# A change to a kernel

A Trainium2 kernel in raw Bass. Each change is traced through the code before it is run; then its result is given, and at the end why.

## The inputs

From the reference program:

~~~python
D_MODEL = 1024
BATCH = 1
SEQ = 512
DEPTH = 2
N_BRANCH = 4
BRANCH_WIDTH = D_MODEL // 2
POOL_WINDOWS = (2, 4, 8, 16)
POOL_GROUPS = len(POOL_WINDOWS)
POOL_GROUP_DIM = BRANCH_WIDTH // POOL_GROUPS
HGRN_HEAD_DIM = 128
HGRN_HEADS = BRANCH_WIDTH // HGRN_HEAD_DIM
HGRN_CHUNK = 64
GMLP_CHUNK = 128
GMLP_GROUPS = 4
GMLP_GROUP_DIM = BRANCH_WIDTH // GMLP_GROUPS
FOX_HEAD_DIM = 128
FOX_HEADS = BRANCH_WIDTH // FOX_HEAD_DIM
FOX_BLOCK = 128
N_IN = BRANCH_WIDTH * (1 + 4 + 2 + 3) + FOX_HEADS
PEER_HEADS = 8
PEER_N_KEYS = 128
PEER_N_EXPERTS = PEER_N_KEYS * PEER_N_KEYS
PEER_TOPK = 16
PEER_QUERY_DIM = 256
PEER_HALF = PEER_QUERY_DIM // 2
PEER_BLOCK = 128
ALPHA = (2.0 * DEPTH) ** 0.25
BETA = (8.0 * DEPTH) ** -0.25
LN_EPS = 1e-5
RMS_EPS = 1e-6
NEG_BIG = -1e30
kernel_name = "hybrid_pool_hgrn2_gmlp_fox_peer_deepnorm"
_drawn_inputs = setup_inputs
def setup_inputs(seed: int = 0) -> dict:
    key = jax.random.key(seed)
    ks = jax.random.split(key, 24)
    f32 = jnp.float32
    L, D, W = DEPTH, D_MODEL, BRANCH_WIDTH
    def nrm(k, shape, scale):
        return jax.random.normal(k, shape, f32) * scale
    return {
        "x": nrm(ks[0], (BATCH, SEQ, D), 1.0),
        "w_in": nrm(ks[1], (L, D, N_IN), D ** -0.5),
        "b_fox_f": nrm(ks[2], (L, FOX_HEADS), 0.1),
        "pool_w": nrm(ks[3], (L, POOL_GROUPS, POOL_GROUP_DIM, POOL_GROUP_DIM), POOL_GROUP_DIM ** -0.5),
        "pool_scale": 1.0 + nrm(ks[4], (L, W), 0.02),
        "hgrn_lb_logits": nrm(ks[5], (L, W), 0.1),
        "hgrn_norm_g": 1.0 + nrm(ks[6], (L, HGRN_HEAD_DIM), 0.02),
        "gmlp_ln_g": 1.0 + nrm(ks[7], (L, W), 0.02),
        "gmlp_ln_b": nrm(ks[8], (L, W), 0.02),
        "gmlp_ws": nrm(ks[9], (L, GMLP_GROUPS, GMLP_CHUNK, GMLP_CHUNK), 0.02),
        "gmlp_bs": 1.0 + nrm(ks[10], (L, GMLP_GROUPS, GMLP_CHUNK), 0.01),
        "w_gate": nrm(ks[11], (L, D, N_BRANCH * D), D ** -0.5),
        "b_gate": nrm(ks[12], (L, N_BRANCH * D), 0.02),
        "w_branch": nrm(ks[13], (L, N_BRANCH, W, D), BETA * W ** -0.5),
        "w_out": nrm(ks[14], (L, D, D), BETA * D ** -0.5),
        "ln1_g": 1.0 + nrm(ks[15], (L, D), 0.02),
        "ln1_b": nrm(ks[16], (L, D), 0.02),
        "peer_wq": nrm(ks[17], (L, D, PEER_HEADS * PEER_QUERY_DIM), D ** -0.5),
        "peer_keys": nrm(ks[18], (L, 2, PEER_HEADS, PEER_N_KEYS, PEER_HALF), PEER_HALF ** -0.5),
        "peer_u": nrm(ks[19], (L, PEER_N_EXPERTS, D), D ** -0.5),
        "peer_v": nrm(ks[20], (L, PEER_N_EXPERTS, D), BETA),
        "ln2_g": 1.0 + nrm(ks[21], (L, D), 0.02),
        "ln2_b": nrm(ks[22], (L, D), 0.02),
    }
def setup_inputs(seed=0):
    import zlib
    import numpy as np
    out = dict(_drawn_inputs(seed))
    spreads = {}
    factors = {'b_fox_f': 3.092,
     'pool_scale': 3.573,
     'hgrn_lb_logits': 8.0,
     'hgrn_norm_g': 4.133,
     'gmlp_ln_g': 29.332,
     'gmlp_ln_b': 29.96,
     'gmlp_bs': 14.59,
     'b_gate': 4.354}
    for name, (base, spread) in spreads.items():
        noise = np.random.default_rng([zlib.crc32(name.encode()), seed]).standard_normal(out[name].shape)
        drawn = base * np.exp(spread * noise) if base else spread * noise
        out[name] = __import__('jax').numpy.asarray(drawn.astype(out[name].dtype))
    for name, factor in factors.items():
        out[name] = (out[name] * factor).astype(out[name].dtype)
    return out
~~~

## The kernel

This version passes the check below. Parts that the changes do not touch are left out, as marked.

~~~python
import math
from contextlib import ExitStack
import concourse.bass as bass
from concourse import mybir
F32 = mybir.dt.float32
F32R = mybir.dt.float32r
U32 = mybir.dt.uint32
U16 = mybir.dt.uint16
BF16 = mybir.dt.bfloat16
ALU = mybir.AluOpType
ACT = mybir.ActivationFunctionType
AX = mybir.AxisListType.X
ds = bass.ds
P = 128
D_MODEL = 1024
SEQ = 512
DEPTH = 2
KT = D_MODEL // P
# ... lines 19 to 24 left out
PAIRS = PEER_HEADS * TOPK
N_LISTS = 2 * PEER_HEADS
# ... lines 27 to 33 left out
FORGET_ROWS = (0, 32, 64, 96)
DIAG = 8
EC = 4
NG = P // EC
FAR = P
TD = SEQ - FAR
DT = TD // P
TB = 32
NTB = TD // TB
# ... lines 43 to 46 left out
NG_AHEAD = AHEAD_ROUTE + AHEAD_SPREAD
NG_FULL = NG - NG_AHEAD
GATES_EARLY = 6
GATES_AHEAD = 16
# ... lines 51 to 59 stand in the diff
N_HI, N_HG, N_GV, N_FV = range(4)
W_IN_ORDER = (0, 1, 5, 7, 2, 8, 3, 4, 6, 9)
def make_link(eng, sem, start=0):
    done = [0]
# ... lines 64 to 71 left out
def matmul_split(nc, out, lhsT, rhs, first, last):
    (lh, ll), (rh, rl) = lhsT, rhs
    nc.tensor.matmul(out, lh, rl, start=first, stop=False)
# ... lines 75 to 80 left out
def build_program(nc, a):
    with ExitStack() as whole:
# ... lines 83 to 94 left out
        sem = Signals()
        layers_seen = {}
        def sb(ctx, name, shape, dt=F32, side="left"):
            n = layers_seen[name] = layers_seen.get(name, -1) + 1
            return ctx.enter_context(nc.sbuf_tensor(f"{name}_{n}" if n else name, shape, dt, side=side))
        bank = [whole.enter_context(nc.psum_tensor(f"bank{i}", [P, 512], F32)) for i in range(8)]
# ... lines 101 to 107 left out
        ident = sb(whole, "ident", [P, P])
        iota_row = sb(whole, "iota_row", [P, P])
# ... lines 110 to 188 left out
        class Norm:
# ... lines 190 to 197 left out
            def tokens(self, t):
# ... lines 199 to 202 left out
            def moments(self, dve, link, t, add, before=lambda half: None):
                s, V = self.s, nc.vector
                tok = self.tokens(t)
                for half in range(2):
                    part = tok[:, half * 512:(half + 1) * 512]
# ... lines 208 to 214 left out
            def scale(self, dve, link, t):
                s, V = self.s, nc.vector
                tok = self.tokens(t)
# ... lines 218 to 241 left out
            def low(self, dve, t):
                for half in range(2):
                    part = (slice(None), slice(4 * half, 4 * half + 4), slice(t * P, (t + 1) * P))
# ... lines 245 to 250 left out
        def enter_stage(layer, projT, projN, ffT, peer_before, load_next, first_block, carried, gate0_raw, gate0, signals):
            n_T, n_N = 3, 2
            n_pairs = n_T + n_N
            with ExitStack() as ctx:
# ... lines 255 to 262 left out
                parts = [early[:, D_MODEL * i:D_MODEL * j].rearrange("p (t d) -> p t d", d=D_MODEL) for i, j in ((0, DT), (DT + 2, DT + 4))]
# ... lines 264 to 279 left out
                with nc.Block() as block:
                    @block.sync
                    def _(sp):
# ... lines 283 to 326 left out
                    def _(pe):
# ... lines 328 to 335 left out
                        def first(t, b):
                            tok = slice(t * P, (t + 1) * P)
# ... lines 338 to 407 left out
                    def _(act):
# ... lines 409 to 452 left out
                    def _(dve):
# ... lines 454 to 458 left out
                        def low(j, b):
# ... lines 460 to 508 left out
                    def _(pool):
                        if layer == 0:
                            constants(nc, pool, None, None, once, lbl, lb_work, lb_exp)
                        else:
                            pool.dma_reset()
                            peer_before.clear(pool)
        def query_stage(layer, merged, early, keys, mixed, qT, load_next, raw, wo_in):
            with ExitStack() as ctx:
# ... lines 517 to 522 left out
                rows = [keys[:, 8 * i:8 * i + 8, :].rearrange("p l n -> p (l n)") for i in range(2)]
# ... lines 524 to 530 left out
                with nc.Block() as block:
                    @block.sync
                    def _(sp):
                        sp.dma_start(x_far[:], x_dram[:, 0]).then_inc(x_in, 16)
                        for j in range(2, 4):
                            sp.wait_ge(wo_low, 2 * j - 2)
                            sp.dma_start(wo_raw[:, j % 2 * 2:j % 2 * 2 + 2, :], a["w_out"][layer, :, 2 * j:2 * j + 2, :]).then_inc(wo_in[j], 16)
                        sp.dma_start(early[:, 0:DT, :], x_dram[:, 1:]).then_inc(x_in, 16)
                        sp.dma_start(norm.g_row, a["ln1_g"][layer].partition_broadcast(P)).then_inc(s["rows_in"], 16)
                        sp.dma_start(norm.b_row, a["ln1_b"][layer].partition_broadcast(P)).then_inc(s["rows_in"], 16)
                        def load(n):
                            for r in range(2):
                                if n == 0:
                                    sp.wait_ge(wo_low, 6 + 2 * r)
                                else:
                                    sp.wait_ge(w_low, 2 * n + r - 1)
                                sp.dma_start(wq_raw[:, r], a["peer_wq"][layer, n][:, 4 * r:4 * r + 4, :]).then_inc(loaded[r], 16)
                        def store(t):
                            sp.wait_ge(s["x_ready"], t + 1)
                            sp.dma_start(a["x_mid"][:, t - 1], norm.tokens(t)).then_inc(s["x_out"], 16)
                        load(0)
                        store(1)
                        load(1)
                        store(2)
                        store(3)
                        load(2)
                        load(3)
                        sp.wait_ge(s["x_out"], 16 * DT)
                        load_next(sp)
                    @block.tensor
                    def _(pe):
# ... lines 562 to 575 left out
                        def out_projection(t, part):
                            for k in range(part * KT // 2, (part + 1) * KT // 2):
                                for half in range(2):
                                    tok, cols = slice(t * P, (t + 1) * P), slice(half * 512, (half + 1) * 512)
                                    mm = matmul_split(nc, bank[2 * t + half][:], (mh[:, k, tok], ml[:, k, tok]),
                                                      (wo_h[:, k, cols], wo_l[:, k, cols]), k == 0, k == KT - 1)
                            mm.then_inc(s["sum_ready"] if part else wo_half, 1)
# ... lines 583 to 585 left out
                        def half_tokens(n, part):
                            b, cols, tok = n // 4, slice(n % 4 * P, (n % 4 + 1) * P), slice(part * 2 * P, (part + 1) * 2 * P)
                            pe.wait_ge(s["low_done"], 4 * part + 4 if part else max(4, n + 1))
# ... lines 589 to 620 left out
                    def keep(eng, copy, i, b, parity):
                        for n in range(4 * b + parity, 4 * b + 4, 2):
                            eng.wait_ge(mm_done, 8 * i + n + 1)
                            copy(qT[:, 2 * i + b, n % 4, :], bank[n][:]).then_inc(kept[parity], 1)
                    @block.scalar
                    def _(act):
                        def copy(o, i):
                            return nc.scalar.activation(o, i, ACT.Copy)
                        def high(i, b):
# ... lines 630 to 635 left out
                            for r in range(2):
                                act.wait_ge(loaded[r], 32 * i + 16 * b + 16)
                                nc.scalar.activation(wq_h[:, b, 4 * r:4 * r + 4, :], wq_raw[:, r], ACT.Copy).then_inc(w_high, 1)
                        nc.scalar.activation(mh[:, 0, :], merged[:, 0, :], ACT.Copy).then_inc(wo_high, 1)
                        for k in range(1, KT):
                            nc.scalar.activation(mh[:, k, :], merged[:, k, :], ACT.Copy)
                            act.wait_ge(wo_in[k // 2], 16)
                            nc.scalar.activation(wo_h[:, k, :], wo_raw[:, k % 4, :], ACT.Copy).then_inc(wo_high, 1)
# ... lines 644 to 659 left out
                    def _(dve):
# ... lines 661 to 663 left out
                        def low(i, b, parts=range(2)):
# ... lines 665 to 702 left out
        for layer in range(DEPTH):
            with ExitStack() as upper:
# ... lines 705 to 738 left out
                def first_u(stage, group):
                    def load(sp, r):
                        half = slice(EC // 2 * r, EC // 2 * (r + 1))
                        sp.dma_start(ur[:, half], a["peer_u"][layer, group, :, half]).then_inc(peer(f"{stage}_u_in{r}"), 16)
# ... lines 743 to 750 stand in the diff
                        with ExitStack() as until_projected:
                            mixed = sb(until_projected, "mixed", [P, 2, KT, SEQ], F32R)
                        qT = sb(ctx, "qT", [P, 4, 4, SEQ])
                        keys = sb(ctx, "keys", [P, N_LISTS, P])
                        load_u = first_u("rt", NG_FULL)
                        def load_next(sp):
                            sp.dma_start(keys[:], a["peer_keys"][layer]).then_inc(peer("rt_keys_in"), 16)
                            for r in range(2):
                                load_u(sp, r)
                        query_stage(layer, merged, far.rows, keys, mixed, qT, load_next, w_raw, wo_in)
                        projecting.close()
                        uh = sb(kept, "u_high", [P, EC, KT, P], F32R, side="right")
# ... lines 763 to 771 stand in the diff
                    return Norm(ctx, "cl", carried[0], None, *carried[1:])
                experts_stage(nc, a, layer, sb, peer, bank, xh, xl, u, far, storing, sem, closing_norm, first_block, project_sems())
        kept.close()
def merge_stage(nc, a, layer, sb, sem, bank, projT, xh, xl, spare, first_w, first_branch, merged, wo_raw, wo_in, clear_entered):
    KW = KT + WT
    with ExitStack() as ctx:
# ... lines 778 to 830 left out
        with nc.Block() as block:
            @block.sync
            def _(sp):
# ... lines 834 to 863 left out
            def _(pool):
                clear_entered(pool)
            @block.tensor
            def _(pe):
                pe.sem_inc(br_mm, 2)
                for m in range(4):
# ... lines 870 to 872 left out
                    def multiply(n, dt, b):
# ... lines 874 to 909 left out
            def _(act):
                act.sem_inc(gated, 2)
                def split_branch(m, parts=None):
# ... lines 913 to 916 left out
                    for part in parts or [slice(0, WT)]:
                        nc.scalar.activation(brh[:, m % 2, part], projT[:, m, part], ACT.Copy).then_inc(br_high, 1)
                def high(n, b):
# ... lines 920 to 924 left out
                    nc.scalar.activation(wh[:, b, needed(n)], raw_of(n, b), ACT.Copy).then_inc(w_high, 1)
                split_branch(0, [slice(k, k + 1) for k in range(2, WT)])
                nc.scalar.activation(projT[:, T_FQ, WT - 1, :], bank[7][:], ACT.Copy).then_inc(last_head, 1)
                act.wait_ge(bias_in, 16)
                for m in range(4):
                    if m in (0, 2):
                        split_branch(m + 1)
                    def sigmoids(n, dt, b, last=False):
# ... lines 933 to 938 left out
                        nc.scalar.activation(gate[:, b, :], gate[:, b, :] if here else bank[b][:], ACT.Sigmoid, bias=b_gate[:, dt, m:m + 1] if isinstance(dt, int) else b_gate[:, ds(dt, 1), m]).then_inc(gated, 1)
# ... lines 940 to 952 left out
            def _(dve):
                V = nc.vector
                dve.sem_inc(w_low, 2)
                dve.sem_inc(prods, 2)
                dve.sem_inc(added, 2)
# ... lines 958 to 971 left out
                def low(n, b):
# ... lines 973 to 1002 left out
class HiddenAhead:
    def __init__(self, nc, a, layer, ctx, sb, sem, bank, x, u, load_next, stage, first, groups, next_stage):
        self.nc, self.a, self.layer, self.bank, self.x, self.first = nc, a, layer, bank, x, first
        self.ur, self.uh, self.ul = u
        self.load_next, self.groups = load_next, groups
        self.next_in = [sem(f"{next_stage}_u_in{r}") for r in range(2)]
        self.next_high, self.next_low, self.next_mm = (sem(f"{next_stage}_{n}") for n in ("u_high", "u_low", "h_mm"))
        self.hid = sb(ctx, f"ahead{first}_hid", [P, EC, TD])
        self.u_in = [sem(f"{stage}_u_in{r}") for r in range(2)]
        self.h_out = [sem(f"ah{first}_h_out{r}") for r in range(2)]
# ... lines 1013 to 1016 left out
    def load(self, sp, n, r):
        H = EC // 2
        sp.wait_ge(self.u_low, EC * n + H * r + H)
        sp.dma_start(self.ur[:, H * r:H * r + H],
                     self.a["peer_u"][self.layer, NG_FULL + self.first + n, :, H * r:H * r + H]).then_inc(self.u_in[r], 16)
    def store(self, sp, n, r):
        H = EC // 2
        sp.wait_ge(self.h_act, EC * n + H * r + H + 4)
        sp.dma_start(self.a["hidden"][self.first + n, :, H * r:H * r + H], self.hid[:, H * r:H * r + H]).then_inc(self.h_out[r], 16)
# ... lines 1026 to 1041 left out
    def high(self, act, n, c):
        act.wait_ge(self.u_in[c // (EC // 2)], 16 * n + 16)
        act.wait_ge(self.h_mm, EC * n + c + 1)
        self.nc.scalar.activation(self.uh[:, c], self.ur[:, c], ACT.Copy).then_inc(self.u_high, 1)
    def low(self, eng, n, c):
        eng.wait_ge(self.u_high, EC * n + c + 1)
        eng.tensor_tensor(self.ul[:, c], self.ur[:, c], as_f32(self.uh[:, c]), ALU.subtract).then_inc(self.u_low, 1)
    def multiply(self, pe, n, c, part=slice(0, KT)):
        xh, xl = self.x
        if part.start == 0:
            pe.wait_ge(self.h_act, EC * n + c + 1)
            pe.wait_ge(self.u_low, EC * n + c + 5)
        for k in range(part.start, part.stop):
            mm = matmul_split(self.nc, self.bank[4 + c][:, 0:TD], (self.uh[:, c, k, :], self.ul[:, c, k, :]),
                              (xh[:, k, FAR:], xl[:, k, FAR:]), k == 0, k == KT - 1)
        if part.stop == KT:
            mm.then_inc(self.h_mm, 1)
    def high_for_next(self, act, c):
        act.wait_ge(self.next_in[c // (EC // 2)], 16)
        act.wait_ge(self.h_mm, EC * self.groups + c + 1)
        self.nc.scalar.activation(self.uh[:, c], self.ur[:, c], ACT.Copy).then_inc(self.next_high, 1)
    def low_for_next(self, eng, c):
        eng.wait_ge(self.next_high, c + 1)
        eng.tensor_tensor(self.ul[:, c], self.ur[:, c], as_f32(self.uh[:, c]), ALU.subtract).then_inc(self.next_low, 1)
    def multiply_for_next(self, pe, c, part=slice(0, KT)):
        xh, xl = self.x
        if part.start == 0:
            pe.wait_ge(self.h_act, EC * self.groups + c + 1)
            pe.wait_ge(self.next_low, c + 1)
        for k in range(part.start, part.stop):
            mm = matmul_split(self.nc, self.bank[4 + c][:, 0:TD], (self.uh[:, c, k, :], self.ul[:, c, k, :]),
                              (xh[:, k, FAR:], xl[:, k, FAR:]), k == 0, k == KT - 1)
        if part.stop == KT:
            mm.then_inc(self.next_mm, 1)
    def gelu(self, act, n, c):
        act.wait_ge(self.h_mm, EC * n + c + 5)
        act.wait_ge(self.h_out[c // (EC // 2)], 16 * n + 16)
        self.nc.scalar.activation(self.hid[:, c, :], self.bank[4 + c][:, 0:TD], ACT.Gelu_apprx_tanh).then_inc(self.h_act, 1)
class Far:
# ... lines 1081 to 1083 left out
        self.rows = sb(ctx, "far_rows", [P, RING, D_MODEL])
# ... lines 1085 to 1100 left out
    def dot(self, dve, m):
        dve.wait_ge(self.landed[m % RING], 16 * (m // RING) + 16)
        row = self.rows[:, m % RING, :]
        self.nc.vector.tensor_tensor_reduce(out=row, in0=row, in1=self.x[:], scale=1.0, scalar=0.0, op0=ALU.mult, op1=ALU.add,
# ... lines 1105 to 1108 left out
    def weigh(self, dve):
        V = self.nc.vector
        dve.wait_ge(self.used, PAIRS)
        V.tensor_scalar(self.x[:], self.x[:], ALPHA, None, ALU.mult)
        dve.wait_ge(self.acted, 1)
        V.tensor_tensor(self.dots[:], self.dots[:], self.gate[:], ALU.mult).then_inc(self.weighed, 1)
        dve.wait_ge(self.weighed, 1)
    def add(self, dve, m):
        dve.wait_ge(self.landed[m % RING], 16 * (m // RING) + 16)
# ... lines 1118 to 1124 stand in the diff
        sc = sb(ctx, "sc", [P, N_LISTS, P])
        sc2 = sb(ctx, "sc2", [P, N_LISTS, P])
        best = sb(ctx, "best", [P, N_LISTS, K])
# ... lines 1128 to 1130 left out
        found = sb(ctx, "found", [P, 2, K // 2, PAIRS])
# ... lines 1132 to 1137 left out
        row, col = found[:, 0, 0, :], found[:, 1, 0, :]
# ... lines 1139 to 1148 left out
        taken = sem("rt_taken")
        chain = sem("rt_chain")
        ahead = HiddenAhead(nc, a, layer, ctx, sb, sem, bank, x, u, load_next, "rt", 0, AHEAD_ROUTE, "sp")
# ... lines 1152 to 1158 left out
        with nc.Block() as block:
            @block.sync
            def _(sp):
                for r in range(2):
                    sp.sem_inc(ahead.h_out[r], 16)
                ahead.loads_and_stores(sp, AHEAD_ROUTE)
            @block.gpsimd
            def _(pool):
                pool.sem_inc(ahead.u_low, 4)
                for chunk in range(EC * AHEAD_ROUTE):
                    ahead.low(pool, chunk // EC, chunk % EC)
                    if chunk == PER_TILE + 2:
                        for m in range(RING):
                            far.gather(pool, m)
                ahead.low_for_next(pool, 0)
            @block.tensor
            def _(pe):
                def score(t):
                    for j in range(4):
                        pe.wait_ge(sc_ready, 4 * t + j + 1)
                        for q in range(4):
                            n = 4 * j + q
                            mm = nc.tensor.matmul(bank[j][:, q * P:(q + 1) * P], qT[:, n // 4, n % 4, t * P:(t + 1) * P],
                                                  keys[:, n, :], start=True, stop=True)
                        mm.then_inc(scored, 1)
# ... lines 1184 to 1190 stand in the diff
                pe.sem_inc(turned, 3)
                pe.sem_inc(ahead.h_mm, 4)
                pe.wait_ge(keys_in, 16)
                score(0)
                for c in range(LEAD):
                    ahead.multiply(pe, 0, c)
                for t in range(NT - 1):
                    chunks(ahead.multiply, pe, t, 0, 2)
                    score(t + 1)
                    chunks(ahead.multiply, pe, t, 2, TURN_AT)
                    if t > 1:
                        turn(t - 1, 4 * t + 12)
                    chunks(ahead.multiply, pe, t, TURN_AT, PER_TILE)
                chunks(ahead.multiply, pe, NT - 1, 0, TURN_AT)
# ... lines 1205 to 1209 left out
            def _(act):
                def keep_scores(t):
                    act.wait_ge(sc_free, t + 1)
                    for j in range(4):
                        act.wait_ge(scored, 4 * t + j + 1)
                        nc.scalar.activation(sc[:, 4 * j:4 * j + 4, :].rearrange("p q n -> p (q n)"), bank[j][:],
                                             ACT.Copy).then_inc(sc_ready, 1)
# ... lines 1217 to 1222 left out
                def exponentials(t):
                    act.wait_ge(shifted, t + 1)
                    nc.scalar.activation(gate[:], gate[:], ACT.Exp).then_inc(expd, 1)
# ... lines 1226 to 1239 stand in the diff
                    ahead.high(act, 0, c)
                keep_scores(0)
                for c in range(LEAD, EC):
# ... lines 1243 to 1259 left out
            def _(dve):
                V = nc.vector
                link = make_link(dve, chain)
                for t in range(NT):
# ... lines 1264 to 1280 left out
                    pairs = best[:].rearrange("p (h two) k -> p h two k", two=2)
# ... lines 1282 to 1324 left out
                    for b in range(4):
                        half = K >> (b + 1)
                        for side in range(2):
                            mask = bit[:, b, side:side + 1, :].to_broadcast([P, half, PAIRS])
                            if b == 0:
                                ins = V.copy_predicated(found[:, side].rearrange("p j (h k) -> p j h k", k=K),
                                                        mask.rearrange("p j (h k) -> p j h k", k=K),
                                                        lists[:, side, half:].unsqueeze(3).to_broadcast([P, half, H, K]))
                            else:
                                ins = V.copy_predicated(found[:, side, 0:half], mask, found[:, side, half:2 * half])
                        link(ins)
                    if t == 0:
                        link(V.scalar_tensor_tensor(out=rankf[:, 0, :], in0=row, scalar=float(P), in1=col, op0=ALU.mult, op1=ALU.add))
                        V.tensor_scalar(far.index[:], rankf[:, 0, :], float(far.base), None, ALU.add).then_inc(far.indexed, 1)
# ... lines 1339 to 1341 left out
                    weights = gate[:] if t else far.gate[:].rearrange("p (h k) -> p h k", k=K)
                    link(V.tensor_tensor(weights, gate[:], total[:].unsqueeze(2).to_broadcast([P, H, K]), ALU.mult))
                    if t:
# ... lines 1345 to 1371 stand in the diff
        kept = sem("sp_kept")
        stored = [sem(f"sp_stored{b}") for b in range(2)]
        TURNS = TB // STEP
        STEPS = NTB * TURNS
# ... lines 1376 to 1408 stand in the diff
                pairs = [P, STEP, P // 2, 2]
                def by_pairs(v):
                    return v.rearrange("p t (h two) -> p t h two", two=2)
# ... lines 1412 to 1492 stand in the diff
                    act.wait_ge(stored[b], 16 * (n // TURNS // 2) + 16)
                    for g in range(4):
                        act.wait_ge(spread, 4 * n + g + 5)
                        nc.scalar.activation(stage[:, b, :, q * STEP + 4 * g:q * STEP + 4 * g + 4],
                                             bank[g][:].rearrange("p (t c) -> p c t", t=4), ACT.Copy).then_inc(kept, 1)
                        if g == 1 and n + 1 < STEPS:
                            one_hot_rows(n + 1)
                        if g == 2 and n + 1 < CHUNKS:
                            ahead.gelu(act, (n + 1) // EC, (n + 1) % EC)
                act.sem_inc(kept, 4)
                act.sem_inc(stored[0], 16)
                act.sem_inc(stored[1], 16)
                act.sem_inc(ahead.h_act, 4)
                one_hot_rows(0)
                two_ahead(ahead.high, ahead.high_for_next, act, high_at[-1])
                for n in range(STEPS):
                    body(n)
                for c in range(MADE_FIRST, EC):
                    ahead.high_for_next(act, c)
            @block.sync
            def _(sp):
                for r in range(2):
                    sp.sem_inc(ahead.h_out[r], 16)
                for n in range(NTB):
                    b = n % 2
                    for group, r in load_at.get(n, ()):
                        if group < AHEAD_SPREAD:
                            ahead.load(sp, group, r)
                        else:
                            ahead.load_for_next_stage(sp, AHEAD_SPREAD, r)
                    for group, half in store_at.get(n, ()):
                        ahead.store(sp, group, half)
                    if n == NTB - 1:
                        sp.wait_ge(ahead.next_low, 2)
                        load_second(sp, 0)
                    sp.wait_ge(kept, 4 * TURNS * (n + 1) + 4)
                    sp.dma_start(a["gates"][:, :, n], stage[:, b].rearrange("p (g c) t -> p g c t", c=EC)).then_inc(stored[b], 16)
                sp.wait_ge(ahead.next_low, 4)
                load_second(sp, 1)
    return [(stored[b], 16 * (NTB // 2) + 16) for b in range(2)], [(ahead.h_out[b], 16 * AHEAD_SPREAD + 16) for b in range(2)]
def experts_stage(nc, a, layer, sb, sem, bank, xh, xl, u, far, storing, projected, closing_norm, first_block, pj):
    V, A = nc.vector, nc.scalar.activation
    H = EC // 2
    with ExitStack() as ctx:
# ... lines 1537 to 1578 left out
        with nc.Block() as block:
            @block.sync
            def _(sp):
# ... lines 1582 to 1637 left out
                if closes:
                    x_dram = a["out"].rearrange("o (t p) d -> p (o t) d", p=P)
                    for t in range(NT):
                        sp.wait_ge(s["x_ready"], t + 1)
                        sp.dma_start(x_dram[:, t], norm.tokens(t)).then_inc(s["x_out"], 16)
                    sp.wait_ge(s["x_out"], 16 * NT)
                else:
                    sp.wait_ge(s["x_ready"], 1)
                    sp.dma_start(a["x_res"][:, 0], norm.tokens(0)).then_inc(s["x_out"], 16)
# ... lines 1647 to 1650 left out
            def _(pool):
                projected.clear(pool)
                for m in range(RING, 2 * PAIRS):
                    far.gather(pool, m)
            @block.tensor
            def _(pe):
                pe.sem_inc(h_mm, 4)
                pe.sem_inc(y_mm, 4)
# ... lines 1659 to 1667 left out
                def output(n, b, first=False):
                    pe.wait_ge(w_low, EC * n + EC + 4)
                    for r in range(2):
                        pe.wait_ge(v_low, EC * n + 2 * r + 6)
                        for t in range(DT):
                            tok = slice(t * P, (t + 1) * P)
# ... lines 1674 to 1679 left out
                def output_by_tile(n, b):
                    pe.wait_ge(w_low, EC * n + EC + 4)
                    for t in range(DT):
                        tok = slice(t * P, (t + 1) * P)
# ... lines 1684 to 1703 left out
            def _(act):
# ... lines 1705 to 1777 left out
            def _(dve):
# ... lines 1779 to 1803 left out
                rows = iter(range(2 * PAIRS))
# ... lines 1805 to 1853 left out
def mixer_stage(nc, a, layer, sb, sem, merging, gate0, bank, x, spare, projT, projN, ffT, ident, ident_r, lvl_mask, neg_mask, head_sel,
                pool_rc, scan_keep, one_minus_lb, minus_rest, fmax, fsum):
    V = nc.vector
    NL = len(LEVELS)
    with ExitStack() as ctx:
# ... lines 1859 to 1912 left out
        after = ([(("level", i), 2) for i in range(NL + 1)] + [(("keys", 0), 1)] + [(("tile", t), 1) for t in range(NT)]
                 + [(("norm", 0), 2)])
        first_step, at = {}, 0
        for part, count in after:
# ... lines 1917 to 1971 left out
        with nc.Block() as block:
            @block.sync
            def _(sp):
                load_gate(sp, 1)
                load_gate(sp, 2)
                for name, dst, src in (
                        ("bfox", b_fox, a["b_fox_f"][layer]), ("poolw", pool_w, a["pool_w"][layer]),
                        ("pools", pool_scale, a["pool_scale"][layer]),
                        ("lng", lng, a["gmlp_ln_g"][layer]),
                        ("lnb", lnb_row, a["gmlp_ln_b"][layer].partition_broadcast(P)),
                        ("ws", ws, a["gmlp_ws"][layer]), ("normg", norm_g, a["hgrn_norm_g"][layer])):
                    sp.dma_start(dst[:], src).then_inc(params_in[name], 16)
                sp.dma_start(bs_row[:].rearrange("p g t -> p (g t)"),
                             a["gmlp_bs"][layer].partition_broadcast(P)).then_inc(params_in["bs"], 16)
                for n in range(GATES_AHEAD - 2):
                    if n:
                        load_gate(sp, n + 2)
                    sp.wait_ge(gl_ready, n + 1)
                    sp.dma_start(a["gate_logits"][n], gl_kept[:, n % 2, :]).then_inc(gl_out[n % 2], 16)
                sp.wait_ge(gl_low, GATES_AHEAD)
                for b in range(2):
                    sp.dma_start(spare[:].rearrange("p (b k n) -> p b k n", b=2, n=P)[:, b],
                                 a["w_merge"][layer, 0, b, :, KT:]).then_inc(mg_loaded[b], 16)
                for n in range(GATES_AHEAD - 2, GATES_AHEAD):
                    sp.wait_ge(gl_ready, n + 1)
                    sp.dma_start(a["gate_logits"][n], gl_kept[:, n % 2, :]).then_inc(gl_out[n % 2], 16)
                for b in range(2):
                    sp.wait_ge(gl_out[b], 16 * (GATES_AHEAD // 2))
            @block.gpsimd
            def _(pool):
                nc.gpsimd.memset(fz[:], 1.0)
                nc.gpsimd.memset(as_f32(forget_k[:]), 1.0)
                nc.gpsimd.memset(fones[:], 1.0).then_inc(fones_done, 1)
                pool.wait_ge(params_in["ws"], 16)
                nc.gpsimd.affine_select(out=ws[:], in_=ws[:], compare_op=ALU.is_ge, fill=0.0, base=0,
                                        pattern=[[0, WT], [1, P]], channel_multiplier=-1).then_inc(ws_masked, 1)
            @block.tensor
            def _(pe):
# ... lines 2010 to 2089 left out
                for i in range(NL + 1):
# ... lines 2091 to 2093 left out
                    for t in range(NT):
                        at = NT * i + t
# ... lines 2096 to 2105 left out
                for t in range(NT):
                    at = NT * (NL + 1) + t
# ... lines 2108 to 2420 left out
                fox_steps(fox, ("keys", 0))
# ... lines 2422 to 2502 left out
~~~

## The check

Each version is built for the chip and then run in the instruction-level simulator with its race detector on. The run must end, and the outputs must be finite and agree with the reference within bounds. A version can fail by a data race, a semaphore race, a deadlock, NaN or inf, wrong values, a read of memory that it has not written, or a refusal by the build. The simulator fills memory that was never written with NaN and refuses most reads of bytes that still belong to an earlier tile.

## Change 1, to the kernel above

~~~diff
--- before.py
+++ after.py
@@ -51,9 +51,12 @@
 GATE0_AT = (1408, 2432)
 N_EXPERTS = P * P
 RING = 5
-FAR_DOTS = (14,) * 7 + (15,) * 2
-FAR_PER_GROUP = FAR_DOTS + (14,) * 4 + (5,) * 8 + (4,) * 8 + (0,) * 2
+FAR_DOTS = (13,) * 8 + (12,) * 2
+FAR_PER_GROUP = FAR_DOTS + (14,) * 3 + (6,) * 6 + (5,) * 10 + (0,) * 2
 PARTS = 3
+STEP = 16
+ROWS_BY_ACT = slice(4, 8)
+LISTED = 28
 WIDE = 4
 N_CAND = WIDE * TOPK + (TOPK - WIDE) * WIDE
 T_POOL, T_HQ, T_GU, T_FQ, T_HF, T_FK = range(6)
@@ -743,8 +746,8 @@
                     return load
                 far = Far(nc, a, layer, sb, peer, upper, x_far)
                 with ExitStack() as ffn:
-                    rowT = sb(ffn, "rowT", [P, TD])
-                    col_pairs = sb(ffn, "col_pairs", [P, TD, 2], BF16)
+                    rowT = sb(ffn, "rowT", [P, TD // STEP, 4])
+                    listed = sb(ffn, "listed", [P, TD // STEP, LISTED, 2], BF16)
                     gateT = sb(ffn, "gateT", [P, TD])
                     gate_part = sb(ffn, "gate_part", [P, TD, 2], BF16)
                     with ExitStack() as ctx:
@@ -763,9 +766,9 @@
                         ul = sb(kept, "u_low", [P, EC, KT, P], F32R, side="right")
                         u = (ur, uh, ul)
                         route_stage(nc, a, layer, sb, peer, bank, qT, keys, (xh, xl), u, first_u("sp", NG_FULL + AHEAD_ROUTE),
-                                    ident, iota_row, rowT, col_pairs, gateT, gate_part, far)
+                                    ident, iota_row, rowT, listed, gateT, gate_part, far)
                     storing = spread_stage(nc, a, layer, sb, peer, bank, (xh, xl), u, first_u("ex", 0), first_u("ex", 1), iota_row, rowT,
-                                           col_pairs, gateT, gate_part)
+                                           listed, gateT, gate_part)
                 first_block = [merged[:].rearrange("p k n -> p (k n)"), *(v[:].rearrange("p c k n -> p (c k n)") for v in (uh, ul))]
                 carried = far.rows[:, 0:DT, :], far.rows[:, DT, :], far.rows[:, DT + 1, :]
                 def closing_norm(ctx):
@@ -1118,7 +1121,7 @@
         dve.wait_ge(self.used, m)
         self.nc.vector.scalar_tensor_tensor(out=self.x[:], in0=self.rows[:, m % RING, :], scalar=self.dots[:, m - PAIRS:m - PAIRS + 1],
                                             in1=self.x[:], op0=ALU.mult, op1=ALU.add).then_inc(self.used, 1)
-def route_stage(nc, a, layer, sb, sem, bank, qT, keys, x, u, load_next, ident, iota_row, rowT, col_pairs, gateT, gate_part,
+def route_stage(nc, a, layer, sb, sem, bank, qT, keys, x, u, load_next, ident, iota_row, rowT, listed, gateT, gate_part,
                 far):
     H, K = PEER_HEADS, TOPK
     with ExitStack() as ctx:
@@ -1184,7 +1187,7 @@
                 def turn(t, scores_kept):
                     pe.wait_ge(routed, t)
                     pe.wait_ge(sc_ready, scores_kept)
-                    pe.wait_ge(taken, 4 * t)
+                    pe.wait_ge(taken, 6 * t)
                     for j, src in enumerate((row, col, gate)):
                         v = src if j < 2 else src[:].rearrange("p h k -> p (h k)")
                         nc.tensor.transpose(bank[3][:, j * P:(j + 1) * P], v, ident[:]).then_inc(turned, 1)
@@ -1226,14 +1229,19 @@
                 def keep_pairs(t):
                     act.wait_ge(turned, 3 * t + 3)
                     tokens = slice((t - 1) * P, t * P)
-                    nc.scalar.activation(rowT[:, tokens], bank[3][:, 0:P], ACT.Copy).then_inc(taken, 1)
-                    nc.scalar.activation(col_pairs[:, tokens, :], bank[3][:, P:2 * P].unsqueeze(2).to_broadcast([P, P, 2]),
-                                         ACT.Copy).then_inc(taken, 1)
+                    steps = slice((t - 1) * P // STEP, t * P // STEP)
+                    by_step = bank[3][:].rearrange("p (v n s) -> p v n s", v=4, s=STEP)
+                    nc.scalar.activation(rowT[:, steps, :], by_step[:, 0, :, ROWS_BY_ACT], ACT.Copy).then_inc(taken, 1)
+                    for v, first, last, at in ((1, 0, STEP, 0), (0, 0, ROWS_BY_ACT.start, STEP),
+                                               (0, ROWS_BY_ACT.stop, STEP, STEP + ROWS_BY_ACT.start)):
+                        nc.scalar.activation(listed[:, steps, at:at + last - first, :],
+                                             by_step[:, v, :, first:last].unsqueeze(3).to_broadcast([P, P // STEP, last - first, 2]),
+                                             ACT.Copy).then_inc(taken, 1)
                     nc.scalar.activation(gateT[:, tokens], bank[3][:, 2 * P:3 * P], ACT.Copy).then_inc(taken, 1)
                     nc.scalar.activation(gate_part[:, tokens, :], bank[3][:, 2 * P:3 * P].unsqueeze(2).to_broadcast([P, P, 2]),
                                          ACT.Copy).then_inc(taken, 1)
                 act.sem_inc(sc_ready, 4)
-                act.sem_inc(taken, 4)
+                act.sem_inc(taken, 6)
                 act.sem_inc(sc_free, 1)
                 act.sem_inc(ahead.h_act, 4)
                 for c in range(LEAD):
@@ -1345,27 +1353,23 @@
                         V.engine_nop().then_inc(routed, 1)
                 dve.wait_ge(ahead.next_low, 1)
                 ahead.low_for_next(nc.vector, 1)
-def spread_stage(nc, a, layer, sb, sem, bank, x, u, load_next, load_second, iota_row, rowT, col_pairs, gateT, gate_part):
-    STEP = 16
+def spread_stage(nc, a, layer, sb, sem, bank, x, u, load_next, load_second, iota_row, rowT, listed, gateT, gate_part):
     with ExitStack() as ctx:
         ahead = HiddenAhead(nc, a, layer, ctx, sb, sem, bank, x, u, load_next, "sp", AHEAD_ROUTE, AHEAD_SPREAD, "ex")
-        hot_row = sb(ctx, "hot_row", [P, STEP, P], BF16)
-        hot_first = sb(ctx, "hot_first", [P, 2, 4, P], BF16)
+        hot_row = sb(ctx, "hot_row", [P, 4, P], BF16)
         hot_col = sb(ctx, "hot_col", [P, 2, PARTS, STEP, P], BF16)
-        col_is = sb(ctx, "col_is", [P, STEP, P], BF16)
+        one_hot = sb(ctx, "one_hot", [P, 2, LISTED, P], BF16)
         gate_mid = sb(ctx, "gate_mid", [P, TD, 2], BF16)
         gate_low = sb(ctx, "gate_low", [P, TD, 2], BF16)
         gate_rest = sb(ctx, "gate_rest", [P, TD])
-        row_pairs = sb(ctx, "row_pairs", [P, TD, 2], BF16)
         parts = (gate_part, gate_mid, gate_low)
         iota_pairs = sb(ctx, "iota_pairs", [P, P // 2, 2], BF16)
         distance = sb(ctx, "distance", [P, 4, P])
         stage = sb(ctx, "stage", [P, 2, P, TB])
-        rows_hot = sem("sp_rows_hot")
         rows_hot_a = sem("sp_rows_hot_a")
         iota_made = sem("sp_iota_made")
         gate_split = sem("sp_gate_split")
-        col_found = sem("sp_col_found")
+        found = sem("sp_found")
         cols_hot = sem("sp_cols_hot")
         chain_a = sem("sp_chain_a")
         spread = sem("sp_spread")
@@ -1376,33 +1380,20 @@
         CHUNKS = EC * AHEAD_SPREAD
         assert CHUNKS == STEPS
         def units_of(n):
-            return (n + 1, slice(0, KT) if n else slice(KT // 2, KT))
-        begun = {c: c - 1 for c in range(2, CHUNKS + 2)}
+            return [(n + 1, slice(KT // 2, KT))] * (n > 0) + [(n + 2, slice(0, KT // 2))]
         made = {c: max(c - 1, 0) for c in range(CHUNKS)}
-        high_at = {begun[c] - 2: c for c in begun}
-        low_at = {begun[c] - 1: c for c in begun}
+        high_at = {c - 3: c for c in range(2, CHUNKS + 2)}
+        low_at = {c - 2: c for c in range(2, CHUNKS + 2)}
         load_at, store_at = {}, {}
         for c in range(1, CHUNKS, 2):
             load_at.setdefault(max(c - 2, 0) // 2, []).append((c // EC + 1, c % EC // 2))
             store_at.setdefault(max(made[c] // 2, 1), []).append((c // EC, c % EC // 2))
-        def scalar_of(v, n, s):
-            return v[:, n * STEP + s:n * STEP + s + 1]
         def two_ahead(step, step_for_next, eng, chunk):
             if chunk < CHUNKS:
                 step(eng, chunk // EC, chunk % EC)
             else:
                 step_for_next(eng, chunk - CHUNKS)
         with nc.Block() as block:
-            @block.gpsimd
-            def _(pool):
-                def body(n):
-                    for g in range(2, 4):
-                        pool.wait_ge(spread, 4 * n + g + 1)
-                        for s in range(4 * g, 4 * g + 4):
-                            ins = nc.gpsimd.tensor_scalar(hot_row[:, s, :], iota_row[:], scalar_of(rowT, n, s), None, ALU.is_equal)
-                        ins.then_inc(rows_hot, 1)
-                for n in range(STEPS):
-                    body(n)
             @block.vector
             def _(dve):
                 V = nc.vector
@@ -1412,81 +1403,88 @@
                 def split_gates(first, last, done):
                     shape = [P, last - first, 2]
                     rest = gate_rest[:, first:last].unsqueeze(2).to_broadcast(shape)
-                    V.tensor_copy(row_pairs[:, first:last, :], rowT[:, first:last].unsqueeze(2).to_broadcast(shape))
                     V.tensor_tensor(gate_rest[:, first:last], gateT[:, first:last], gate_part[:, first:last, 0],
                                     ALU.subtract).then_inc(gate_split, 1)
                     dve.wait_ge(gate_split, done + 1)
                     V.tensor_copy(gate_mid[:, first:last, :], rest).then_inc(gate_split, 1)
                     dve.wait_ge(gate_split, done + 2)
                     V.tensor_tensor(gate_low[:, first:last, :], rest, gate_mid[:, first:last, :], ALU.subtract).then_inc(gate_split, 1)
-                def body(n):
-                    tok = slice(n * STEP, (n + 1) * STEP)
-                    if n:
-                        dve.wait_ge(cols_hot, n)
+                def find(n):
+                    shape = [P, LISTED, P // 2, 2]
                     if n >= 2:
                         dve.wait_ge(spread, 4 * n)
-                    V.tensor_tensor(by_pairs(col_is[:]), iota_pairs[:].unsqueeze(1).to_broadcast(pairs),
-                                    col_pairs[:, tok, :].unsqueeze(2).to_broadcast(pairs), ALU.is_equal).then_inc(col_found, 1)
-                    if n == 0:
-                        split_gates(0, P, 0)
-                    dve.wait_ge(gate_split, 3 if n < P // STEP else 6)
-                    V.tensor_tensor(by_pairs(hot_first[:, n % 2]), iota_pairs[:].unsqueeze(1).to_broadcast([P, 4, P // 2, 2]),
-                                    row_pairs[:, n * STEP:n * STEP + 4, :].unsqueeze(2).to_broadcast([P, 4, P // 2, 2]), ALU.is_equal)
-                    dve.wait_ge(col_found, n + 1)
+                    V.tensor_tensor(by_pairs(one_hot[:, n % 2]), iota_pairs[:].unsqueeze(1).to_broadcast(shape),
+                                    listed[:, n].unsqueeze(2).to_broadcast(shape), ALU.is_equal).then_inc(found, 1)
+                def weigh(n, first, last):
+                    shape = [P, last - first, P // 2, 2]
+                    tok = slice(n * STEP + first, n * STEP + last)
                     for p in range(PARTS):
-                        ins = V.tensor_tensor(by_pairs(hot_col[:, n % 2, p]), by_pairs(col_is[:]),
-                                              parts[p][:, tok, :].unsqueeze(2).to_broadcast(pairs), ALU.mult)
-                    ins.then_inc(cols_hot, 1)
-                    two_ahead(ahead.low, ahead.low_for_next, dve, low_at[n])
-                    if n == 1:
-                        split_gates(P, TD, 3)
+                        ins = V.tensor_tensor(by_pairs(hot_col[:, n % 2, p, first:last]), by_pairs(one_hot[:, n % 2, first:last]),
+                                              parts[p][:, tok, :].unsqueeze(2).to_broadcast(shape), ALU.mult)
+                    ins.then_inc(cols_hot, (last - first) // (STEP // 2))
                 dve.sem_inc(ahead.u_low, 4)
                 V.tensor_copy(iota_pairs[:].rearrange("p h two -> p (h two)"), iota_row[:]).then_inc(iota_made, 1)
                 dve.wait_ge(iota_made, 1)
                 for n in range(STEPS):
-                    body(n)
+                    find(n)
+                    if n == 0:
+                        split_gates(0, P, 0)
+                        dve.wait_ge(found, 1)
+                        weigh(n, 0, STEP // 2)
+                        weigh(n, STEP // 2, STEP)
+                    two_ahead(ahead.low, ahead.low_for_next, dve, low_at[n])
+                    if n:
+                        dve.wait_ge(gate_split, 3 if n < P // STEP else 6)
+                        dve.wait_ge(found, n + 1)
+                        weigh(n, 0, STEP)
+                    if n == 2:
+                        split_gates(P, TD, 3)
                 for c in range(MADE_FIRST, EC):
                     ahead.low_for_next(dve, c)
             @block.tensor
             def _(pe):
+                def rows_of(n, s):
+                    if ROWS_BY_ACT.start <= s < ROWS_BY_ACT.stop:
+                        return hot_row[:, s - ROWS_BY_ACT.start, :]
+                    return one_hot[:, n % 2, STEP + (s if s < ROWS_BY_ACT.start else s - 4), :]
+                def multiply(chunk, part):
+                    if chunk < CHUNKS:
+                        ahead.multiply(pe, chunk // EC, chunk % EC, part)
+                    else:
+                        ahead.multiply_for_next(pe, chunk - CHUNKS, part)
                 def body(n):
-                    pe.wait_ge(cols_hot, n + 1)
                     for g in range(4):
                         pe.wait_ge(kept, 4 * n + g + 1)
+                        if g % 2 == 0:
+                            pe.wait_ge(cols_hot, 2 * n + g // 2 + 1)
                         if g == 1:
                             pe.wait_ge(rows_hot_a, n + 1)
-                        if g >= 2:
-                            pe.wait_ge(rows_hot, 2 * n + g - 1)
-                        for s in range(4):
-                            rows = hot_row[:, 4 * g + s, :] if g else hot_first[:, n % 2, s, :]
+                        for s in range(4 * g, 4 * g + 4):
                             for p in range(PARTS):
-                                mm = nc.tensor.matmul(bank[g][:, s * P:(s + 1) * P], rows, hot_col[:, n % 2, p, 4 * g + s, :],
+                                mm = nc.tensor.matmul(bank[g][:, s % 4 * P:(s % 4 + 1) * P], rows_of(n, s), hot_col[:, n % 2, p, s, :],
                                                       start=p == 0, stop=p == PARTS - 1)
                         mm.then_inc(spread, 1)
                         if g == 1:
-                            chunk, part = units_of(n)
-                            if chunk < CHUNKS:
-                                ahead.multiply(pe, chunk // EC, chunk % EC, part)
-                            else:
-                                ahead.multiply_for_next(pe, 0, part)
+                            for chunk, part in units_of(n):
+                                multiply(chunk, part)
                 pe.sem_inc(spread, 4)
                 pe.sem_inc(ahead.h_mm, 4)
-                ahead.multiply(pe, 0, 1, slice(0, KT // 2))
+                multiply(1, slice(0, KT))
                 for n in range(STEPS):
                     body(n)
-                ahead.multiply_for_next(pe, 1)
+                multiply(CHUNKS + 1, slice(KT // 2, KT))
             @block.scalar
             def _(act):
                 def one_hot_rows(n):
                     act.wait_ge(spread, 4 * n + 2)
                     for s in range(4):
-                        ins = nc.scalar.activation(distance[:, s, :], iota_row[:], ACT.Abs, scale=-1.0, bias=scalar_of(rowT, n, 4 + s))
+                        ins = nc.scalar.activation(distance[:, s, :], iota_row[:], ACT.Abs, scale=-1.0, bias=rowT[:, n, s:s + 1])
                     ins.then_inc(chain_a, 1)
                     act.wait_ge(chain_a, n + 1)
-                    nc.scalar.activation(hot_row[:, 4:8, :], distance[:], ACT.Relu, scale=-1.0, bias=1.0).then_inc(rows_hot_a, 1)
+                    nc.scalar.activation(hot_row[:], distance[:], ACT.Relu, scale=-1.0, bias=1.0).then_inc(rows_hot_a, 1)
                 def body(n):
                     b, q = n // TURNS % 2, n % TURNS
-                    if n < STEPS - 1:
+                    if n in high_at:
                         two_ahead(ahead.high, ahead.high_for_next, act, high_at[n])
                     if n == 0:
                         ahead.gelu(act, 0, 0)
~~~

### Trace

1. Inventory, in diff order.
- Constants: `FAR_DOTS`, `FAR_PER_GROUP`; new `STEP`, `ROWS_BY_ACT`, `LISTED`.
- Tiles: `rowT` becomes [P,24,4]; `listed` [P,24,28,2] replaces `col_pairs`.
- Calls and signatures of the route and spread stages take `listed`.
- Route PE and Act: `taken` goes from 4 to 6 per turn; `keep_pairs` reads `bank[3]` by step.
- Spread tiles: `one_hot` [P,2,28,P] replaces `col_is` and `hot_first`; `hot_row` shrinks; `row_pairs` goes; semaphore `found` replaces `col_found`; `rows_hot` goes.
- Spread schedule: `units_of`, `high_at`, `low_at`; the Pool block is removed.
- Spread DVE: `find`, `weigh`, a new loop. Spread PE: `rows_of`, `multiply`, new waits. Spread Act: bias from `rowT[:, n, s:s + 1]`.

2. Far counts. `FAR_DOTS` was 98+30 = 128 and is now 104+24 = 128 = `PAIRS`. The whole tuple is 128+42+36+50 = 256 = 2·`PAIRS`, against 128+56+40+32 = 256. The length is 10+3+6+10+2 = 31, against 9+4+8+8+2 = 31. The consumer is left out; the totals match.

3. Route `taken`. `keep_pairs` raises 1 (rowT) + 3 (listed) + 2 (gates) = 6. The preload is 6, and `turn(t)` waits for 6t: turn(1) needs 6, turn(2) needs 12, turn(3) needs 18. The preload alone meets turn(1); turn(2) and turn(3) are each met exactly when the preceding `keep_pairs` has finished, so `bank[3]` is not overwritten while `keep_pairs` reads it.

4. Listed layout. `bank[3]` splits as v=4, n=8, s=16; v=0 is row and v=1 is col. Cols 0..15 go to 0..15, rows 0..3 to 16..19, rows 8..15 to 20..27. That fills all 28. Steps for t=1 are 0..7, and for t=3 they are 16..23. Rows 4..7 go to `rowT[:, steps, :]`, shape [P,8,4]. In `rows_of`, s=0 gives 16, s=3 gives 19, s=8 gives 20, s=15 gives 27. Every slot is written before the spread block reads it. ScalarE may read PSUM and write bf16 to SBUF, and values up to 127 are exact in bf16.

5. Space. The outer pair was 1536+1536 bytes and is 384+2688: no growth. The spread tiles were 4096+2048+4096+1536 = 11776 and are 1024+14336 = 15360, up 3584 bytes per partition. The total cannot be formed from the printed lines.

6. Chunk schedule. `STEPS` is 24 and `CHUNKS` 24. Old `high_at` held c-3 and `low_at` c-2 for c=2..25, and the new tables are the same. PE now does all of chunk 1 first; body(0) begins chunk 2; body(1) ends 2 and begins 3; body(23) ends 24 and begins 25; the tail ends 25. Every half runs once and in order.

7. Can these starts deadlock? Body n starts chunk n+2, which needs `low(n+2)`, made in DVE step n after `find(n)`. That low needs `high(n+2)`, made in Act body n-1 (before body 0 for n=0). Act body n-1 opens after the copies of step n-2. `h_act` must reach n+3: preload 4 plus gelus 0..n-2, the last of them in Act body n-3 (body 0 for n=2). `gelu(n+1)` in Act body n needs chunk n+1, ended by PE body n at g=1. At n=23, next-stage chunk 1 needs `next_low` 2, given by DVE step 23. No cycle appears.

8. Buffer reuse. `find(n)` waits for `spread` at 4n, that is preload 4 plus bodies 0..n-2, so `one_hot` and `hot_col` slot n%2 are free: at n=2, 8 means body 0 is done. `weigh(n)` stands behind it on the same engine. Act rewrites `hot_row` after `spread` 4n+2, past g=1 of body n-1, its only reader. `cols_hot` rises by 1+1 at n=0 and by 2 afterwards; PE waits 2n+1 at g=0 and 2n+2 at g=2, right for tokens 0..7 and 8..15. The Pool block took its `rows_hot` waits with it, and rows 8..15 are now covered by `cols_hot`, since `find` precedes `weigh` and completes first.

9. An engine instruction now raises a semaphore by 2: `ins.then_inc(cols_hot, (last - first) // (STEP // 2))`. The Trainium skill's quick reference says compute semaphores increment by 1. Whether the builder refuses 2 is not shown, so this remains a smaller risk.

10. Same-engine reads on DVE. The old body had `dve.wait_ge(gate_split, 3 if n < P // STEP else 6)` before the products for every n, n=0 included. The new wait sits under `if n:`. Is it replaced for n=0? The order is `find(0)`, then `split_gates(0, P, 0)`: gate_rest raises to 1, wait 1; gate_mid raises to 2, wait 2; `V.tensor_tensor(gate_low[...]).then_inc(gate_split, 1)` raises to 3, with no wait after it. Then `dve.wait_ge(found, 1)`, then `weigh(0, 0, 8)`.

11. `found` is raised by `find(0)`, issued before `gate_low` is written, so that wait says nothing about `gate_low`. In `weigh(0, 0, 8)`, p=0 reads gate_part (route stage) and p=1 reads gate_mid (ordered by wait 2). p=2 reads `gate_low[:, 0:8, :]`, written by the instruction that nobody has waited on. The second `weigh` reads tokens 8..15 of it, equally without a wait.

12. Do the two products in between order it? The skill's VectorE page says DRAIN does not make a same-engine read-after-write safe. It measured that one intervening DVE op removes the staleness, so the chip may well read right values. A detector that goes by semaphores has no edge. The code itself guards such pairs even over intervening work: `dve.wait_ge(found, n + 1)` follows `ahead.low`, and at n=0 the `found` wait follows three other DVE instructions. For n≥1 `gate_split` 3 is waited. The second half, `split_gates(P, TD, 3)` at n=2, is first read at n=8 behind the wait for 6. Only step 0 lacks the edge.

13. Weighing. Layout, counts, slot reuse and the chunk pipeline close. The open access is the write of `gate_low` against its read in `weigh(0, ...)`, with no semaphore between them on any schedule. The forecast is a data race reported at the first step of the spread stage; the lesser doubts are the increment of 2, the 3584 bytes, and a detector that accepts intervening operations.

Verdict before the run: it fails with a data race (chance of passing: 24 in 100).

### Result

The version failed with a data race.

~~~text
RaceCondition: Single-core race (core 0)
READ(gate_low) without proper synchronization with prior op WRITE(gate_low) which is DVE instruction #1088, but this READ is only synchronized with DVE instructions through #1087.
Prior Instruction I-7947 : DVE TensorTensor wait:S[sp_gate_split]>=2 out=[dt.bfloat16@gate_low_set:[[768, 128], [1, 256]]] in=[dt.float32@gate_rest_set:[[384, 128], [1, 128], [0, 2]], dt.bfloat16@gate_mid_set:[[768, 128], [1, 256]]] op=AluOpType.subtract  update:S[sp_gate_split]++1
Current Instruction I-7951 : DVE TensorTensor out=[dt.bfloat16@hot_col_set+4096:[[12288, 128], [1, 1024]]] in=[dt.bfloat16@one_hot_set:[[7168, 128], [1, 1024]], dt.bfloat16@gate_low_set:[[768, 128], [2, 8], [0, 64], [1, 2]]] op=AluOpType.mult  update:S[sp_cols_hot]++1
~~~

## Trying a fix

Steps 10 to 13 found it. I-7947 is the `gate_low` subtraction, DVE #1088, whose `gate_split` increment to 3 nobody awaits. I-7951 is the p=2 product of `weigh(0, 0, 8)`: `hot_col` offset 4096, `cols_hot` +1. The wait under `if n:` omitted step 0.

~~~diff
--- before.py
+++ after.py
@@ -1430,4 +1430,5 @@
                     if n == 0:
                         split_gates(0, P, 0)
+                        dve.wait_ge(gate_split, 3)
                         dve.wait_ge(found, 1)
                         weigh(n, 0, STEP // 2)
~~~

`split_gates(0, P, 0)` raises `gate_split` exactly to 3 before the new wait, so both step-0 `weigh` calls read a finished `gate_low` and the wait cannot deadlock. Later steps already wait for 3 or 6. No space or count changes. The run stopped at the first spread step, so a later fault could still be hidden: the double `cols_hot` increment, the far counts, or the chunk pipeline against left-out lines. Those recount cleanly, so a pass is more likely. Chance of passing: 83 in 100.

The patched version passed the check.

The pass confirms the edge at step 0; nothing was run on a chip. The patch cures the fault and undoes no part of the change. It gives up only a possible overlap: the `p = 0` and `p = 1` products read `gate_part` and `gate_mid`, not `gate_low`, and now wait for it too. No other printed place needs the same mend. The cause's "nobody awaits" is too wide: steps 1 to 7 wait for 3; only step 0 did not.

## Why change 1 failed

The rule is that program order does not make a same-engine read-after-write safe; it comes from the message and the Trainium skill's VectorE page. Before the change, `dve.wait_ge(gate_split, 3 if n < P // STEP else 6)` stood ahead of the products at every `n`. That page also measured on trn2 that one intervening DVE op removes the staleness. Two products stand between here, so a chip would likely read right values (not run).

The trace in hindsight. The forecast was right, and steps 10 and 11 decided it. Step 7 is false at `n = 0` in one clause: chunk 1 is ended by `multiply(1, slice(0, KT))` before `body(0)`, as step 6 says, and not by PE body 0; its answer on deadlock does not change. The counts recompute: sums of 128 and 256, 31 entries, 6 `taken` per turn, 28 listed slots, 3584 bytes of growth, `cols_hot` 2n+1 and 2n+2.

The patched version keeps the increment of 2 from step 9 and the growth from step 5, so neither is refused by build or simulator. The message settles the last doubt of step 13: the detector does not accept two intervening operations as an order. Step 2 rested on a left-out consumer and step 5 on a total that could not be formed; the pass covers both.

To carry over. When a loop's wait is moved under a condition such as `if n:`, list for the excluded trip every producer that wait covered, and check that the last increment, not just the earlier ones, is still awaited before the first read of what it signals, even when that read is on the same engine.
